# A change to a kernel

A Trainium2 kernel in raw Bass. Each change is traced through the code before it is run; then its result is given, and at the end why.

## The inputs

From the reference program:

~~~python
D_MODEL = 1024
BATCH = 1
SEQ = 256
DEPTH = 2
M_HEADS = 4
M_HEAD_DIM = 256
M_WIDTH = M_HEADS * M_HEAD_DIM
M_CHUNK = 128
CONV_WIDTH = 5
ATT_SLOTS = 8
ATT_HEAD_DIM = 64
ATT_PATTERNS = ((128, 1), (512, 4), (2048, 16))
N_PATTERNS = 3
ATT_HEADS = ATT_SLOTS * N_PATTERNS
ATT_WIDTH = ATT_HEADS * ATT_HEAD_DIM
ATT_OUT = ATT_SLOTS * ATT_HEAD_DIM
D_FF = -(-8 * D_MODEL // (3 * 256)) * 256
DN_ALPHA = (2 * DEPTH) ** 0.25
DN_BETA = (8 * DEPTH) ** -0.25
LN_EPS = 1e-5
NEG = -1e30
IN_SECTIONS = (2 * M_WIDTH, M_WIDTH, M_WIDTH, 4 * M_HEADS, 3 * ATT_WIDTH, 2 * D_MODEL)
N_IN = sum(IN_SECTIONS)
SSM_HEAD_DIM = 64
SSM_HEADS = D_MODEL // SSM_HEAD_DIM
SSM_WIDTH = SSM_HEADS * SSM_HEAD_DIM
SSM_GROUPS = 2
SSM_STATE = 128
SSM_CONV = 7
SSM_CHUNK = 128
ATTN_HEAD_DIM = 64
ATTN_HEADS = D_MODEL // ATTN_HEAD_DIM
ATTN_KV_HEADS = ATTN_HEADS // 4
ATTN_WIDTH = ATTN_HEADS * ATTN_HEAD_DIM
KV_WIDTH = ATTN_KV_HEADS * ATTN_HEAD_DIM
WINDOW = 128
ATTN_BLOCK = 128
def setup_inputs(seed=0):
    out = dict(first_inputs(seed))
    for name, value in second_inputs(seed + 1).items():
        if name != "x":
            out[name + "_2"] = value
    return out
def setup_inputs(seed=0):
    import zlib
    import numpy as np
    out = dict(_drawn_inputs(seed))
    spreads = {}
    factors = {'conv_w': 3.649,
     'conv_b': 64.0,
     'gn_w': 32.603,
     'b_ada': 3.549,
     'conv_b_2': 3.745,
     'attn_sink_2': 8.0,
     'ffn_conv_b_2': 8.0}
    for name, (base, spread) in spreads.items():
        noise = np.random.default_rng([zlib.crc32(name.encode()), seed]).standard_normal(out[name].shape)
        drawn = base * np.exp(spread * noise) if base else spread * noise
        out[name] = __import__('jax').numpy.asarray(drawn.astype(out[name].dtype))
    for name, factor in factors.items():
        out[name] = (out[name] * factor).astype(out[name].dtype)
    return out
~~~

## The kernel

This version passes the check below. Parts that the changes do not touch are left out, as marked.

~~~python
from contextlib import ExitStack
import math
import numpy as np
import concourse.bass as bass
from concourse import mybir
F32 = mybir.dt.float32
F32R = mybir.dt.float32r
ACT = mybir.ActivationFunctionType
ALU = mybir.AluOpType
AX = mybir.AxisListType.X
P = 128
T = 256
TT = T // P
D = 1024
KT = D // P
DEPTH = 2
# ... lines 17 to 20 left out
FP = FT // 2
# ... lines 22 to 30 left out
SPLIT = 2
HALF = CHUNK // 2
AHEAD = SPLIT
KB = 1024
# ... lines 35 to 40 stand in the diff
V_GN = V_CB + 2 * KT
V_LN1G, V_LN1B, V_LN2G, V_LN2B = (V_GN + KT * n for n in range(1, 5))
V_QS = V_LN2B + KT
V_END = V_QS + NPAT * SLOTS // 2
# ... lines 45 to 48 left out
def due(chunks, step):
    def until(n):
        return n + (AHEAD - 1 if chunks[n][0] in PROMPT else AHEAD) if n >= 0 else AHEAD - 1
    n = chunks.index(step)
    return range(until(n - 1) + 1, until(n) + 1)
def interleave(cover, steps):
    out, done = [], 0
    for n, c in enumerate(cover):
        out.append(c)
        want = (n + 1) * len(steps) // len(cover)
        out += steps[done:want]
        done = want
    return out
# ... lines 62 to 65 left out
def plan_first():
# ... lines 67 to 69 left out
        for slot, kind in ((0, "ml_scores"), (1, "ml_weigh"), (2, "ml_values"), (3, "ml_centre"), (5, "ml_turn")):
# ... lines 71 to 74 left out
    plan = [("u", 0)]
# ... lines 76 to 122 left out
def first_block(nc, ctx, A, hT, k):
    def sb(name, shape, dtype=F32):
        return ctx.enter_context(nc.sbuf_tensor(name, shape, dtype))
    def sem(name):
        return ctx.enter_context(nc.semaphore(name))
    ones_d, ident, eps, one = k["ones_d"], k["ident"], k["eps"], k["one"]
    vsum = k["vsum"]
    PB, MB = k["PB"], k["MB"]
# ... lines 131 to 146 left out
    def column(name, shape, at):
        return nc.alloc_sbuf_tensor_at(name, shape, F32, offset=k["ones1_at"] + at)
# ... lines 149 to 162 left out
    def place(name, shape, at, dtype=F32):
        shift = 0 if at < 60 else 128 if name.startswith("uP") else 512 if at >= 76 else 0
        return nc.alloc_sbuf_tensor_at(name, shape, dtype, offset=area + at * KB + shift)
# ... lines 166 to 186 left out
    W = place("W", [P, 2, 3 * T], 76)
# ... lines 188 to 190 left out
    S = place("S", [P, 2, 2, 2 * T], 76)
# ... lines 192 to 196 left out
    sq = place("sq", [P, KT, T], 92)
# ... lines 198 to 202 left out
    s_used = sem("weights_used")
# ... lines 204 to 275 left out
        kind, N = step
        return kind, N, *divmod(N, COUNT1[kind])
    def held(l, i):
        step = ("w2", FP * l - 1) if i == 0 else ("wo", 4 * l + 3)
# ... lines 280 to 283 left out
        return (kind, N) in HELD1 or kind == "wa" and N % 4 == 3
# ... lines 285 to 292 left out
        kind, N, l, i = local(step)
# ... lines 294 to 304 left out
    def subtract(eng, step, half):
# ... lines 306 to 310 left out
    PIECES = [(0, 0, 0, T), (0, 1, P, T), (1, 0, 0, P), (1, 1, 0, T)]
    PLACE = [0, T, T + P, 2 * T]
# ... lines 313 to 338 left out
    k.update(place=place, cen=cen, sq=sq, rstd=rstd, lnv=lnv, fold=fold, vecs=vecs, zc=zc, await_raw=await_raw,
             load_raw=load_raw, load_gates=load_gates, round_first=round_first, rest_first=rest_first,
             modulations=(s_ada, len(ADAS)), products=(s_used, 2 * len(MAIN1)), last_var=(s_var, 2 * DEPTH),
             s_scaled=s_scaled, turned=(s_hm, MH * DEPTH))
# ... lines 343 to 357 left out
    def tensor(pe):
        def split(step, half):
            pe.wait_ge(s_lo_dve, rests(step, half))
            return part(w_hi, step, half), part(w_lo, step, half)
# ... lines 362 to 371 left out
        def project(step, x, parts=None):
# ... lines 373 to 381 left out
        def project_first(step, x, ready, idle=0):
# ... lines 383 to 406 left out
        def attention_scores(l, n):
            pair, j = divmod(n, 2)
# ... lines 409 to 431 left out
        def attention_values(l, n):
            pair, j = divmod(n, 2)
# ... lines 434 to 449 left out
        for step in PLAN1:
# ... lines 451 to 597 left out
    def scalar(act):
# ... lines 599 to 606 left out
        def round_weights(n, halves=(0, 1)):
            if n >= len(MAIN1):
                return
            step = MAIN1[n]
            c = CHUNKS1.index(step)
            act.wait_ge(s_landed[c % RING], 16 * (c // RING + 1))
            for half in halves:
                if n >= SPLIT:
                    act.wait_ge(s_used, 2 * (n - SPLIT) + half + 1)
                act.activation(part(w_hi, step, half), raw_half(step, half), ACT.Copy).then_inc(s_hi, 1)
        for step in PLAN1:
# ... lines 618 to 720 left out
            elif kind == "att_v":
                pair, j = divmod(i, 2)
# ... lines 723 to 762 left out
    def vector(dve):
# ... lines 764 to 784 left out
        def rest_weights(n, halves=(0, 1)):
            if n < len(MAIN1):
                first = CHUNKS1.index(MAIN1[n - 1]) + 1 if n else 0
                for c in range(first, CHUNKS1.index(MAIN1[n])) if 1 in halves else ():
                    modulate(CHUNKS1[c])
                for half in halves:
                    subtract(dve, MAIN1[n], half)
# ... lines 792 to 800 left out
        for step in PLAN1:
# ... lines 802 to 842 left out
            elif kind == "gate_rows":
# ... lines 844 to 851 left out
                dve.tensor_tensor(gsrc[:], gate[:, 0::2, :], fcum[:], ALU.subtract).then_inc(s_rows, 1)
# ... lines 853 to 857 left out
                dve.tensor_tensor(rows[:, :, 1, :], rows[:, :, 0, :], fcum[:], ALU.subtract).then_inc(s_rows, 1)
# ... lines 859 to 893 left out
            elif kind == "ml_centre":
# ... lines 895 to 915 left out
                for tt in range(TT):
                    ins = dve.scalar_tensor_tensor(out=htok[:, N % 2, tt, :], in0=MB[2 + tt][:, 0:MD],
                                                   scalar=scale[:, tt, 0:1], in1=htok[:, N % 2, tt, :],
                                                   op0=ALU.mult, op1=ALU.add).then_inc(s_mcen, 1)
# ... lines 920 to 922 left out
            elif kind in ("o_take", "gbr_take"):
# ... lines 924 to 926 left out
                if kind == "o_take":
                    dve.wait_ge(s_hm, N + 1)
                    dve.scalar_tensor_tensor(out=hm[:, 2 * i:2 * i + 2, :], in0=th[:], scalar=1.0,
                                             in1=hm[:, 2 * i:2 * i + 2, :], op0=ALU.add, op1=ALU.mult).then_inc(s_hp, 1)
                    dve.wait_ge(s_hp, N + 1)
                else:
                    dve.tensor_scalar(gab[:, 2 * i:2 * i + 2, :], th[:], 1.0, 0.5, ALU.add, ALU.mult).then_inc(s_thu, 1)
# ... lines 934 to 941 left out
            elif kind == "att_s":
                b = i % 2
                pair, j = divmod(i, 2)
# ... lines 945 to 964 left out
            elif kind == "att_v":
                pair, j = divmod(i, 2)
                dve.wait_ge(s_oh, N + 1)
                hi, lo = (o[:, pair, :].rearrange("p (a j b) -> p j a b", j=2, b=2)[:, j] for o in (o_hi, o_lo))
                dve.tensor_tensor(lo, MB[2][:, 0:P].rearrange("p (a b) -> p a b", b=2), hi.bitcast(F32),
                                  ALU.subtract).then_inc(s_o, 1)
# ... lines 971 to 974 left out
            elif kind == "wb" and i == 0:
# ... lines 976 to 984 left out
                dve.tensor_tensor(mix_lo[:, 0:4, :], mix[:, 0:4, :], mix_hi[:, 0:4, :].bitcast(F32),
                                  ALU.subtract).then_inc(s_ml, 1)
# ... lines 987 to 993 left out
            elif kind == "wa":
                b = result(step)
                pair = slice(2 * i, 2 * i + 2)
                link(dve.tensor_tensor(sth[i % 2][:], halves(PB[b][:]), gab[:, pair, :], ALU.mult))
                dve.tensor_tensor(mix[:, pair, :], mix[:, pair, :], sth[i % 2][:], ALU.add).then_inc(s_mix, 1)
                dve.wait_ge(s_mix, 6 * l + 3 + i)
                dve.wait_ge(s_mh, 3 * l + i)
                dve.tensor_tensor(mix_lo[:, pair, :], mix[:, pair, :], mix_hi[:, pair, :].bitcast(F32),
                                  ALU.subtract).then_inc(s_ml, 1)
# ... lines 1003 to 1005 left out
            elif kind == "wo":
                b = result(step)
                for half in range(2):
                    kt = 2 * i + half
                    dve.scalar_tensor_tensor(out=hT[:, kt, :], in0=PB[b][:, half * T:(half + 1) * T],
                                             scalar=mod[:, 2 * KT + kt:2 * KT + kt + 1], in1=hT[:, kt, :],
                                             op0=ALU.mult, op1=ALU.add).then_inc(s_pre, 1)
                dve.wait_ge(s_pre, 16 * l + 2 * i + 2)
            elif kind == "ln":
                if i == 1:
                    for kt in range(KT):
# ... lines 1017 to 1020 left out
                        dve.scalar_tensor_tensor(out=hT[:, kt, :], in0=MB[kt // 2][:, kt % 2 * T:(kt % 2 + 1) * T],
                                                 scalar=mod[:, 5 * KT + kt:5 * KT + kt + 1], in1=hT[:, kt, :],
                                                 op0=ALU.mult, op1=ALU.add).then_inc(s_pre, 1)
                    dve.wait_ge(s_pre, 16 * l + 2 * KT)
                dve.wait_ge(s_mean, N + 1)
                for n in range(4):
                    part = slice(2 * n, 2 * n + 2)
                    mean = NB[i][0][:, 0:T].rearrange("p (o t) -> p o t", o=1).to_broadcast([P, 2, T])
                    dve.tensor_tensor(cen[:, part, :], hT[:, part, :], mean, ALU.subtract).then_inc(s_cen, 1)
# ... lines 1030 to 1050 left out
            elif kind == "w3":
# ... lines 1052 to 1058 left out
                dve.tensor_tensor(hid_lo[:, 2 * i:2 * i + 2, :], hf[:], hid_hi[:, 2 * i:2 * i + 2, :].bitcast(F32),
                                  ALU.subtract).then_inc(s_hid, 1)
# ... lines 1061 to 1071 left out
SH, SP, SG, SN = 16, 64, 2, 128
TAPS2, TAPS_FF = 7, 3
XBC = 12
# ... lines 1075 to 1081 left out
V2_D = V2_CB + XBC
V2_SN = V2_D + KT
V2_N2 = V2_SN + KT
V2_FW = V2_N2 + KT
V2_FB = V2_FW + TAPS_FF * FT
# ... lines 1087 to 1105 stand in the diff
            plan += [("wg", i), ("wu", i)]
        if i >= 1:
            plan += [("wd", i - 1)]
    return plan + [("add", 0)]
WEIGHTED2 = ("xbc", "ak2", "av2", "aq2", "z", "wo2", "wg", "wu", "wd")
PLAN2 = [(kind, COUNT2[kind] * l + i) for l in range(DEPTH) for kind, i in plan_second()]
CHUNKS2 = [s for s in PLAN2 if s[0] in WEIGHTED2]
MAIN2 = [s for s in CHUNKS2 if s[0] != "xbc"]
HELD2 = [("wd", FP * l + FP - 1) for l in range(DEPTH - 1)]
ROTATED2 = [s for s in PLAN2 if s[0] in WEIGHTED2 and s[0] not in ("wo2", "wd") or s[0] in ("group_norm", "rms") and s[1] % 2 == 0]
ROTATED2.append(("rms", 2 * DEPTH))
RAW0 = len(CHUNKS1) % RING
ENDS = {"hi": 2 * len(MAIN1), "lo_dve": 2 * len(MAIN1), "used": 2 * len(MAIN1), "u": 16 * DEPTH, "uf": 16 * DEPTH,
        "uh": 16 * DEPTH, "hid": DEPTH * FP, "hidh": DEPTH * FP, "hf": DEPTH * FP, "th": DEPTH * FP, "zc": 8 * DEPTH,
        "cacc": 8 * DEPTH, "asc": 2 * SLOTS * DEPTH, "am": SLOTS * DEPTH, "ae": SLOTS * DEPTH, "an": SLOTS * DEPTH, "at": 2 * SLOTS * DEPTH, "pt": 2 * SLOTS * DEPTH, "av": 2 * SLOTS * DEPTH,
        "o": SLOTS * DEPTH, "oh": SLOTS * DEPTH, "var": 2 * DEPTH, "rstd": 2 * DEPTH, "small": 32, "one": DEPTH,
        "gw_hi": DEPTH, "gw_lo": DEPTH, "pre": 16 * DEPTH}
# ... lines 1123 to 1127 left out
def second_block(nc, ctx, A, hT, k):
    def sb(name, shape, dtype=F32):
        at = free[0]
        free[0] = at + -(-4 * math.prod(shape[1:]) // 32) * 32
        return nc.alloc_sbuf_tensor_at(name, shape, dtype, offset=at)
    def parked(name, shape):
        at = spare[0]
        spare[0] = at + -(-4 * math.prod(shape[1:]) // 32) * 32
        return nc.alloc_sbuf_tensor_at(name, shape, F32, offset=at)
    def sem(name):
        return ctx.enter_context(nc.semaphore(name))
    ones_d, ones_g, ident, eps, one = k["ones_d"], k["ones_m"], k["ident"], k["eps2"], k["one"]
    free, spare = [k["base"]], [k["cact_at"]]
    PB, MB = k["PB"], k["MB"]
    raw, w_hi, w_lo, u_hi, u_lo, weights_at = (k[n] for n in ("raw", "w_hi", "w_lo", "u_hi", "u_lo", "weights_at"))
    vec = parked("vec2", [P, DEPTH, V2_END])
    wdt = parked("wdt", [P, DEPTH, KT, 2 * SH])
    alog = parked("alog", [SH, DEPTH, 2])
    bdt = parked("bdt", [2 * SH, DEPTH])
# ... lines 1147 to 1153 stand in the diff
    zc = sb("zc2", [P, 2, 2, T + 2 * pad])
    zf = sb("zf", [P, 2, 2, T + 2 * padf])
    cacc = sb("cacc2", [P, 2, T])
    cth = sb("cth2", [P, 2, T])
    aexp = sb("aexp", [SH, 2])
    cols = nc.alloc_sbuf_tensor_at("cols", [P, 2, TT, 2, SH], F32, offset=k["ones1_at"])
    band = sb("band", [P, AH, 3 * P])
    mx = sb("mx2", [P, ABUF, 2, 2])
# ... lines 1162 to 1168 stand in the diff
    xbc = place("xbc", [P, XBC, T], 0)
# ... lines 1170 to 1183 stand in the diff
    kT = place("kT2", [P, KV, T], 74)
    vA = place("vA2", [P, TT, KV * 64], 78)
    sq = place("sq2", [P, KT, T], 0)
    grs = place("grs", [P, SG, T], 8)
# ... lines 1188 to 1191 left out
    S = place("S2", [P, ABUF, 2, 2, T], 12)
# ... lines 1193 to 1200 left out
     s_at, s_pt, s_av, s_o, s_oh, s_var, s_rstd, s_small, s_landed, s_dve, s_act, s_one16, s_dw_hi, s_dw_lo, s_x) = (
# ... lines 1202 to 1217 left out
    s_ach = sem("decay_rows_rounded")
    s_acl = sem("decay_rows_rest")
# ... lines 1220 to 1223 left out
    s_cbm = sem("cb_masked")
    s_xt = sem("x_turned")
    s_xtok = sem("x_tokens_ready")
    s_bc = sem("decay_spread")
    s_ex = sem("decay_exponents_ready")
    s_ee = sem("decay_exps_ready")
    s_w = sem("ssd_weights_ready")
    s_y = sem("ssd_values_done")
    s_yT = sem("ssd_output_ready")
    s_zth = sem("z_tanh_ready")
    s_zs = sem("z_silu_ready")
    s_yg = sem("ssd_gated")
    s_ysq = sem("ssd_squares_ready")
# ... lines 1237 to 1241 left out
    s_q = sem("queries_ready")
# ... lines 1243 to 1245 left out
    PIECES = [(0, 0, 0, T), (0, 1, P, T), (1, 0, 0, P), (1, 1, 0, T)]
    PLACE = [0, T, T + P, 2 * T]
    def local(step):
        kind, N = step
        return kind, N, *divmod(N, COUNT2[kind])
    def held(l, i):
# ... lines 1252 to 1258 stand in the diff
        return 2 * CHUNKS2.index(step) + 2
    def rests(step, half):
        return 2 * MAIN2.index(step) + half + 1
    def raw_half(step, half):
        return raw[:, slot2(CHUNKS2.index(step)), half * HALF:(half + 1) * HALF]
    def part(w, step, half):
        return w[:, MAIN2.index(step) % SPLIT, half * HALF:(half + 1) * HALF]
    def subtract(eng, step, half):
        eng.wait_ge(s_hi, ENDS["hi"] + 2 * MAIN2.index(step) + half + 1)
        eng.tensor_tensor(part(w_lo, step, half), raw_half(step, half), part(w_hi, step, half).bitcast(F32),
                          ALU.subtract).then_inc(s_lo_dve, 1)
# ... lines 1270 to 1272 left out
        kind, N, l, i = local(step)
# ... lines 1274 to 1277 left out
    def sync(sp):
# ... lines 1279 to 1284 left out
        for c in range(len(CHUNKS2)):
# ... lines 1286 to 1297 left out
            if CHUNKS2[c][0] == "wg" and CHUNKS2[c][1] in [FP * l + 2 for l in range(DEPTH - 1)]:
                sp.wait_ge(s_o, ENDS["o"] + SH // 2 * (CHUNKS2[c][1] // FP + 1))
# ... lines 1300 to 1304 left out
    def tensor(pe):
        def split(step, half):
            pe.wait_ge(s_lo_dve, ENDS["lo_dve"] + rests(step, half))
            return part(w_hi, step, half), part(w_lo, step, half)
# ... lines 1309 to 1361 left out
        def accumulate(step, banks, x, tile, first, last, halves=(0, 1)):
# ... lines 1363 to 1385 left out
        def sum_squares(out, norm, pair):
            pe.wait_ge(s_sq, 4 * (norm - 1) + pair + 1)
# ... lines 1388 to 1390 left out
        def attention_scores(l, n):
            kv, j = divmod(n, 2)
            U = PAIRS * l + n
            if n == 0:
                pe.wait_ge(s_q, 4 * l + 4)
# ... lines 1396 to 1406 left out
        def attention_turn(l, n):
            U = PAIRS * l + n
            pe.wait_ge(s_an, ENDS["an"] + U + 1)
            if n == 0:
                pe.wait_ge(s_yrs, SG * l + SG)
# ... lines 1412 to 1430 left out
        for step in PLAN2:
# ... lines 1432 to 1476 left out
            elif kind == "cb":
                pe.wait_ge(s_xbc, 6 * l + 2)
                for g in range(SG):
                    for s in range(TT):
                        m = pe.matmul(MB[g][:, s * T:(s + 1) * T], xbc[:, KT + g, s * P:(s + 1) * P],
                                      xbc[:, KT + SG + g, :], start=True, stop=True)
                m.then_inc(s_cb, 1)
            elif kind == "x_turn":
# ... lines 1485 to 1487 left out
                if i >= 2:
                    pe.wait_ge(s_xtok, N - 1)
                tt, t0 = i // 2, i % 2 * 4
# ... lines 1491 to 1517 stand in the diff
                if N == 0:
                    pe.wait_ge(s_const, 5)
                for n in range(4):
                    m = pe.matmul(out[:, 0:T], ones_g[:], sq[:, 4 * i + n, :], start=n == 0, stop=n == 3)
# ... lines 1522 to 1534 stand in the diff
                    pe.wait_ge(s_o, ENDS["o"] + KT * l + 2 * (i - 4) + 2)
                if i == 7:
                    accumulate_last(step, PB, (o_hi, o_lo), 2 * (i % 4), 2 * l + 1)
                else:
                    accumulate(("wo2", N), PB, (y_hi, y_lo) if i < 4 else (o_hi, o_lo), 2 * (i % 4), i == 0, False,
                               (0,) if kind == "wo2" else (1,))
# ... lines 1541 to 1550 left out
    def scalar(act):
# ... lines 1552 to 1559 left out
        def round_weights(n, halves=(0, 1)):
            if n >= len(CHUNKS2) or CHUNKS2[n] not in MAIN2:
                return
            act.wait_ge(s_landed[slot2(n)], landed2(n))
            main = MAIN2.index(CHUNKS2[n])
            for half in halves:
                if main >= SPLIT:
                    act.wait_ge(s_used, ENDS["used"] + done(MAIN2[main - SPLIT]) - 1 + half)
                else:
                    act.wait_ge(*k["products"])
                act.activation(part(w_hi, CHUNKS2[n], half), raw_half(CHUNKS2[n], half), ACT.Copy).then_inc(s_hi, 1)
# ... lines 1571 to 1576 left out
        for step in PLAN2:
# ... lines 1578 to 1581 left out
            if kind == "rms":
                act.preload_act_table_set(LOG_EXP)
                if N == 0:
                    shift = k["vecs"][:, DEPTH - 1, V_LN2B:V_LN2B + KT]
                    for kt in range(KT):
                        act.wait_ge(k["s_scaled"], kt + 1)
                        act.activation(sqn[:, kt, :], k["cen"][:, kt, :], ACT.Square, bias=shift[:, kt:kt + 1]).then_inc(s_sq0, 1)
                for n in range(4) if N else ():
                    act.wait_ge(s_x, ENDS["pre"] + 4 * (N - 1) + n + 1)
                    act.activation(sqn[:, 2 * n:2 * n + 2, :], hT[:, 2 * n:2 * n + 2, :], ACT.Square).then_inc(s_sq, 1)
                for n in held(l, i) if N else ():
                    round_weights(n, (0,))
# ... lines 1594 to 1596 left out
                act.activation(rstd[:], lnv[:], ACT.Exp, scale=-0.5).then_inc(s_rstd, 1)
                for n in range(4):
                    act.wait_ge(s_uf, ENDS["uf"] + 8 * N + 2 * n + 2)
                    act.activation(u_hi[:, 2 * n:2 * n + 2, :], uf[:, 2 * n:2 * n + 2, :], ACT.Copy)\
                       .then_inc(s_uh, 2)
                for n in held(l, i) if N else ():
# ... lines 1603 to 1609 stand in the diff
                act.wait_ge(s_dtb, l + 1)
                for d in range(2):
                    act.dma_start(dtr[:, d, :], dflat[SH * d:SH * (d + 1), :]).then_inc(s_dtd, 16)
            elif kind == "dt_rows":
                act.wait_ge(s_dtd, 32 * l + 32)
                act.preload_act_table_set(LOG_EXP)
                link(act.activation(aexp[:], alog[:, l], ACT.Exp))
                link(act.activation(spl[:], dtr[:], ACT.Abs))
                link(act.activation(spl[:], spl[:], ACT.Exp, scale=-1.0))
                act.activation(spl[:], spl[:], ACT.Ln, bias=one[0:SH, :]).then_inc(s_sp, 1)
            elif kind == "xbc":
                b, n = result(step), 6 * l + XBC_ORDER.index(i)
                if n >= 2:
# ... lines 1623 to 1628 stand in the diff
                b = result(step)
                act.wait_ge(s_cbm, l + 1)
                for half in range(2):
                    for lo in (0, 64):
                        ins = act.activation(kT[lo:lo + 64, half::2, :], halves(PB[b][64 * half:64 * half + 64, :]),
                                             ACT.Copy)
                ins.then_inc(s_k, 1)
            elif kind == "av2":
                b = result(step)
                act.activation(vA[:], halves(PB[b][:]), ACT.Copy).then_inc(s_v, 1)
            elif kind == "aq2":
                b = result(step)
                dst = qT[:, 2 * i:2 * i + 2, :].rearrange("p a (j t) -> p (a j) t", t=P)[:, :, ::-1]
                act.activation(dst, PB[b][:].rearrange("p (a t) -> p a t", t=P), ACT.Copy, scale=0.125)\
                   .then_inc(s_q, 1)
            elif kind == "z":
                b = result(step)
                if i < 2:
                    act.wait_ge(s_xbc, 6 * l + 6)
                if N >= 2:
# ... lines 1649 to 1664 stand in the diff
                    act.preload_act_table_set(LOG_EXP)
                out = PB[turn(step)] if i == 0 else MB[2]
                link(act.activation(grs[:, i, :], out[:, 0:T], ACT.Ln, bias=eps[:, 0:1]))
                act.activation(grs[:, i, :], grs[:, i, :], ACT.Exp, scale=-0.5).then_inc(s_yrs, 1)
                for n in range(2):
                    pair = slice(4 * i + 2 * n, 4 * i + 2 * n + 2)
                    act.wait_ge(s_yf, 2 * N + n + 1)
                    act.activation(y_hi[:, pair, :], yT[:, pair, :], ACT.Copy).then_inc(s_yh, 1)
            elif kind == "att2_t":
                for odd in range(2):
# ... lines 1675 to 1677 left out
                    act.activation(PT[:, odd].rearrange("p a b -> p (a b)"), MB[2 + odd][:], ACT.Copy).then_inc(s_pt, 1)
            elif kind == "att2_v":
                kv, j = divmod(i, 2)
                act.wait_ge(s_av, ENDS["av"] + 2 * N + 2)
                act.activation(o_hi[:, 2 * kv:2 * kv + 2, j * P:(j + 1) * P][:, :, ::-1],
                               halves(MB[2][:, 0:2 * P]), ACT.Copy).then_inc(s_oh, 1)
# ... lines 1684 to 1692 left out
            elif kind == "wg":
# ... lines 1694 to 1697 left out
                act.activation(zf[:, i % 2, :, padf:padf + T], halves(PB[b][:]), ACT.Copy).then_inc(s_zf, 1)
            elif kind == "wu":
# ... lines 1700 to 1702 left out
                act.activation(hid_hi[:, 2 * i:2 * i + 2, :], hf[:], ACT.Copy).then_inc(s_hidh, 1)
    def vector(dve):
# ... lines 1705 to 1726 left out
        def rest_weights(n, halves=(0, 1)):
            if n < len(CHUNKS2) and CHUNKS2[n] in MAIN2:
                for half in halves:
                    subtract(dve, CHUNKS2[n], half)
        dve.wait_ge(s_small, ENDS["small"] + 80)
        for step in PLAN2:
# ... lines 1733 to 1736 left out
            if kind == "rms":
# ... lines 1738 to 1741 left out
                for n in range(5):
# ... lines 1743 to 1747 left out
                    if n:
                        pair = slice(2 * n - 2, 2 * n)
                        dve.wait_ge(s_uh, ENDS["uh"] + 8 * N + 2 * n)
                        dve.tensor_tensor(u_lo[:, pair, :], uf[:, pair, :], u_hi[:, pair, :].bitcast(F32),
                                          ALU.subtract).then_inc(s_u, 2)
# ... lines 1753 to 1755 left out
                if N == 0:
# ... lines 1757 to 1761 left out
                    dve.memset(ones_g[:], 1.0 * SG / D).then_inc(s_const, 1)
                    dve.wait_ge(s_const, 5)
                if i == 0:
                    dve.wait_ge(s_dw_hi, ENDS["gw_hi"] + l + 1)
# ... lines 1766 to 1771 stand in the diff
                dve.wait_ge(s_dtd, 32 * l + 32)
                dve.wait_ge(s_sp, l + 1)
                link(dve.scalar_tensor_tensor(out=dtr[:], in0=dtr[:], scalar=0.0, in1=spl[:], op0=ALU.max, op1=ALU.add))
# ... lines 1775 to 1781 stand in the diff
            elif kind == "dt_columns":
# ... lines 1783 to 1793 stand in the diff
                dve.wait_ge(s_tri, 16 * l + 16)
                for g in range(SG):
                    for (d, s, t0, t1), at in zip(PIECES, PLACE):
                        ins = dve.tensor_tensor(cbm[:, g, at:at + t1 - t0], MB[g][:, s * T + t0:s * T + t1],
                                                tri[:, at:at + t1 - t0], ALU.mult)
                ins.then_inc(s_cbm, 1)
                dve.wait_ge(s_cbm, l + 1)
            elif kind == "z":
                dve.wait_ge(s_zth, N + 1)
                b = turn(step)
                dve.scalar_tensor_tensor(out=zs[:, 2 * i:2 * i + 2, :], in0=sth[i % 2][:], scalar=1.0,
                                         in1=two(PB[b][:]), op0=ALU.add, op1=ALU.mult).then_inc(s_zs, 1)
            elif kind == "x_turn":
                if i == 0:
                    dve.wait_ge(s_col, l + 1)
                dve.wait_ge(s_xt, N + 1)
                for d in range(2):
                    to = xtok[d][:, i // 2, i % 2 * 512:i % 2 * 512 + 512].rearrange("p (h c) -> p h c", c=SP)
                    dt = cols[:, 1, i // 2, d, i % 2 * 8:i % 2 * 8 + 8].rearrange("p (h o) -> p h o", o=1)
# ... lines 1813 to 1841 stand in the diff
                for n in range(2):
                    for kt in range(4 * i + 2 * n, 4 * i + 2 * n + 2):
                        ins = dve.scalar_tensor_tensor(out=yT[:, kt, :], in0=yT[:, kt, :], scalar=column(l, V2_SN + kt),
                                                       in1=grs[:, i, :], op0=ALU.mult, op1=ALU.mult)
                    ins.then_inc(s_yf, 1)
                for n in range(2):
                    pair = slice(4 * i + 2 * n, 4 * i + 2 * n + 2)
                    dve.wait_ge(s_yh, 2 * N + n + 1)
                    dve.tensor_tensor(y_lo[:, pair, :], yT[:, pair, :], y_hi[:, pair, :].bitcast(F32),
                                      ALU.subtract).then_inc(s_yn, 1)
            elif kind == "att2_s":
# ... lines 1853 to 1856 left out
                if i >= ABUF:
                    dve.wait_ge(s_at, ENDS["at"] + 2 * (N - ABUF) + 2)
# ... lines 1859 to 1868 left out
                dve.tensor_tensor(es[:, b], sink, mx[:, b], ALU.subtract).then_inc(s_am, 1)
# ... lines 1870 to 1879 left out
            elif kind == "att2_v":
# ... lines 1881 to 1883 left out
                dve.tensor_tensor(lo, two(MB[2][:, 0:2 * P]), hi.bitcast(F32), ALU.subtract).then_inc(s_o, 1)
# ... lines 1885 to 1896 left out
            elif kind == "wu":
# ... lines 1898 to 1905 left out
                dve.tensor_tensor(hid_lo[:, 2 * i:2 * i + 2, :], hf[:], hid_hi[:, 2 * i:2 * i + 2, :].bitcast(F32),
                                  ALU.subtract).then_inc(s_hid, 1)
# ... lines 1908 to 1918 left out
    k.update(last_bank=PB[ROTATED2.index(("rms", 2 * DEPTH)) % BANKS], sqn=sqn, y=uf, rstd2=rstd, lnv2=lnv, final=final, s_sq=s_sq)
    return {"sync": sync, "tensor": tensor, "scalar": scalar, "vector": vector, "gpsimd": gpsimd}
def epilogue(nc, ctx, A, hT, k):
    def sem(name):
        return ctx.enter_context(nc.semaphore(name))
    sq, y, rstd, lnv, w = k["sqn"], k["y"], k["rstd2"], k["lnv2"], k["final"]
    s_y, s_out = sem("final_ready"), sem("output_stored")
# ... lines 1926 to 1928 left out
    def sync(sp):
        for n in range(4):
            sp.wait_ge(s_y, 2 * n + 2)
# ... lines 1932 to 1939 left out
    def scalar(act):
        act.preload_act_table_set(LOG_EXP)
        for n in range(4):
            act.wait_ge(s_x, added + n + 1)
            act.activation(sq[:, 2 * n:2 * n + 2, :], hT[:, 2 * n:2 * n + 2, :], ACT.Square).then_inc(s_sq, 1)
# ... lines 1945 to 1948 left out
        act.activation(rstd[:], lnv[:], ACT.Exp, scale=-0.5).then_inc(s_rstd, 1)
    def vector(dve):
        dve.wait_ge(s_rstd, ENDS["rstd"] + norms + 1)
        for kt in range(KT):
            dve.scalar_tensor_tensor(out=y[:, kt, :], in0=hT[:, kt, :], scalar=w[:, kt:kt + 1], in1=rstd[:],
                                     op0=ALU.mult, op1=ALU.mult).then_inc(s_y, 1)
# ... lines 1955 to 1957 left out
def prologue(nc, ctx, A, hT, k):
    def sem(name):
        return ctx.enter_context(nc.semaphore(name))
    place, cen, sq, rstd, lnv, fold, vecs, zc = (
# ... lines 1962 to 1974 left out
    s_w = [sem(f"x_weights_landed{i}") for i in range(KT)]
    s_row, s_rowc, s_rowd = sem("bias_row_projected"), sem("bias_row_copied"), sem("bias_row_stored")
    psum = k["PB"]
    k.update(s_rowc=s_rowc, s_rowd=s_rowd, bias_row=bias_row)
    def sync(sp):
        sp.dma_start(x[:], A["xT"]).then_inc(s_x, 16)
        sp.dma_start(c[:], A["c"].to_broadcast([P, D])).then_inc(s_c, 16)
        sp.dma_start(vecs[:], A["vec1"]).then_inc(s_in, 16)
        sp.dma_start(k["ident"][:], A["ident"]).then_inc(s_in, 16)
# ... lines 1984 to 1986 left out
        for i in range(KT):
            if i == KT // 2:
                k["load_raw"](sp, 0)
            sp.dma_start(w[:, i, :], A["first_ada"][i]).then_inc(s_w[i], 16)
# ... lines 1991 to 2005 left out
    def scalar(act):
# ... lines 2007 to 2009 left out
        for n in range(2):
            act.wait_ge(s_cen, n + 1)
            act.activation(sq[:, 4 * n:4 * n + 4, :], cen[:, 4 * n:4 * n + 4, :], ACT.Square).then_inc(s_sq, 1)
# ... lines 2013 to 2017 left out
        act.activation(rstd[:], lnv[:], ACT.Exp, scale=-0.5).then_inc(s_rstd, 1)
        k["round_first"](act)
        act.wait_ge(s_row, 1)
        act.activation(bias_row[:], psum[2][0:AH, :], ACT.Copy).then_inc(s_rowc, 1)
    def vector(dve):
        pad = TAPS1 // 2
        dve.memset(k["ones_d"][:], 1.0 / D).then_inc(s_const, 1)
        dve.memset(k["ones_m"][:], 1.0 / MD).then_inc(s_const, 1)
        dve.memset(k["vsum"][:], 1.0).then_inc(s_const, 1)
        dve.memset(k["one"][:], 1.0).then_inc(s_const, 1)
# ... lines 2028 to 2034 left out
        for n in range(2):
            part = slice(4 * n, 4 * n + 4)
            mean = psum[0][:, 0:T].rearrange("p (o t) -> p o t", o=1).to_broadcast([P, 4, T])
            dve.tensor_tensor(cen[:, part, :], x[:, part, :], mean, ALU.subtract).then_inc(s_cen, 1)
        dve.wait_ge(s_cen, 2)
        dve.wait_ge(s_c, 17)
        for i in range(KT):
            dve.wait_ge(s_w[i], 16)
# ... lines 2043 to 2051 left out
        dve.tensor_tensor(fold[:, 1, :], dots[:, 0:KT], vecs[:, 0, V_ADA:V_ADA + KT], ALU.add).then_inc(s_dve, 1)
        dve.scalar_tensor_tensor(out=fold[:, 0, :], in0=dots[:, KT:2 * KT], scalar=1.0,
                                 in1=vecs[:, 0, V_ADA + KT:V_ADA + 2 * KT], op0=ALU.add, op1=ALU.add).then_inc(s_dve, 1)
# ... lines 2055 to 2062 left out
        def sb(name, shape, dtype=F32):
            return ctx.enter_context(nc.sbuf_tensor(name, shape, dtype))
# ... lines 2065 to 2069 left out
        k["MB"] = [ctx.enter_context(nc.psum_tensor(f"mixed{i}", [P, 2 * T], F32)) for i in range(4)]
# ... lines 2071 to 2111 left out
def columns(w, width=PAIR):
    layers, r, cols = w.shape
    w = w.reshape(layers, r // P, P, cols // width, width // P, P).transpose(0, 3, 2, 4, 1, 5)
    return w.reshape(layers, cols // width, P, r // P * width)
def rows_of(w, tiles=2):
    layers, r, cols = w.shape
# ... lines 2118 to 2204 left out
~~~

## The check

Each version is built for the chip and then run in the instruction-level simulator with its race detector on. The run must end, and the outputs must be finite and agree with the reference within bounds. A version can fail by a data race, a semaphore race, a deadlock, NaN or inf, wrong values, a read of memory that it has not written, or a refusal by the build. The simulator fills memory that was never written with NaN and refuses most reads of bytes that still belong to an earlier tile.

## Change 1, to the kernel above

~~~diff
--- before.py
+++ after.py
@@ -35,6 +35,7 @@
 TURN, VALUES = 2, 3
 ABUF = 3
 BANKS = 4
+WBUF = 4
 LOG_EXP = "natural_log_exp_and_others"
 V_ADA, V_NEXT, V_CW = 0, 6 * KT, 8 * KT
 V_CB = V_CW + TAPS1 * 2 * KT
@@ -1087,19 +1088,20 @@
 V2_SINK = V2_FB + FT
 V2_END = V2_SINK + AH
 PAIRS = AH // 2
-ATT2 = """s0 a0 e0 g b0 s1 p0 a1 e1 b1 s2 p1 t0 a2 e2 v0 b2 s3 p2 t1 a3 e3 v1 s4 p3 t2 b3 e4 v2 s5 p4 t3 a4 e5 v3
-s6 p5 t4 b4 e6 v4 s7 p6 t5 a5 e7 v5 p7 t6 b5 v6 a6 t7 b6 v7 a7""".split()
+SSD = """z0 z1 x0 x1 z2 x2 x3 D0 D1 W0 W1 z3 V0 D2 D3 W2 W3 k0 Y0 V1 D4 D5 W4 W5 l0 Y1 V2 D6 D7 W6 W7 q0 Y2 V3 D8 D9 W8 W9 q1 Y3
+V4 D10 D11 W10 W11 G q2 Y4 V5 D12 D13 W12 W13 q3 Y5 V6 D14 D15 W14 W15 a0 Y6 b0""".split()
+ATT2 = """V7 s0 a1 Y7 e0 s1 b1 p0 g e1 s2 p1 t0 a2 e2 v0 s3 p2 t1 b2 e3 v1 s4 p3 t2 a3 e4 v2 s5 p4 t3 b3 e5 v3 s6 p5 t4 a4 e6 v4
+s7 p6 t5 b4 a5 e7 v5 p7 t6 b5 a6 v6 t7 b6 v7 a7""".split()
 COUNT2 = {"rms": 2, "dt": 1, "dt_rows": 1, "xbc": XBC // 2, "dt_columns": 1, "cb": 1, "ak2": 1, "av2": 1, "aq2": 4, "z": 4,
-          "x_turn": 4, "ssd": SH + VALUES, "group_norm": 2, "att2_s": PAIRS, "att2_e": PAIRS, "att2_p": PAIRS, "att2_t": PAIRS, "att2_v": PAIRS, "wo2": 8, "wo2_rest": 8,
+          "x_turn": 4, "ssd_decay": SH, "ssd_weights": SH, "ssd_values": SH // 2, "ssd_gate": SH // 2, "group_norm": 2, "att2_s": PAIRS, "att2_e": PAIRS, "att2_p": PAIRS, "att2_t": PAIRS, "att2_v": PAIRS, "wo2": 8, "wo2_rest": 8,
           "wg": FP, "wu": FP, "wd": FP, "add": 1}
 def plan_second():
     plan = [("rms", 0), ("xbc", 4), ("dt", 0), ("xbc", 5), ("dt_rows", 0), ("xbc", 0), ("cb", 0)]
     plan += [("xbc", 1), ("dt_columns", 0), ("xbc", 2), ("xbc", 3)]
-    ssd = [("x_turn", i) for i in range(4)] + [("ssd", i) for i in range(SH + VALUES)]
-    plan += interleave([("z", i) for i in range(4)] + [("ak2", 0), ("av2", 0)] + [("aq2", i) for i in range(4)], ssd)
-    plan.insert(plan.index(("ssd", 11)) + 1, ("group_norm", 0))
-    kinds = {"s": "att2_s", "e": "att2_e", "p": "att2_p", "t": "att2_t", "v": "att2_v", "a": "wo2", "b": "wo2_rest"}
-    plan += [("group_norm", 1) if word == "g" else (kinds[word[0]], int(word[1:])) for word in ATT2]
+    kinds = {"z": "z", "x": "x_turn", "D": "ssd_decay", "W": "ssd_weights", "V": "ssd_values", "Y": "ssd_gate", "k": "ak2",
+             "l": "av2", "q": "aq2", "s": "att2_s", "e": "att2_e", "p": "att2_p", "t": "att2_t", "v": "att2_v",
+             "a": "wo2", "b": "wo2_rest"}
+    plan += [("group_norm", "Gg".index(word)) if word in "Gg" else (kinds[word[0]], int(word[1:])) for word in SSD + ATT2]
     plan += [("rms", 1)]
     for i in range(FP + 1):
         if i < FP:
@@ -1147,7 +1149,6 @@
     final = parked("final_weight", [P, KT])
     wdt_hi = sb("wdt_hi", [P, KT, 2 * SH], F32R)
     wdt_lo = sb("wdt_lo", [P, KT, 2 * SH], F32R)
-    rstd_at = free[0]
     rstd = sb("rstd2", [P, T])
     lnv = sb("lnv2", [P, T])
     pad, padf = TAPS2 // 2, TAPS_FF // 2
@@ -1162,7 +1163,7 @@
     nmx = sb("nmx2", [P, ABUF, 2, 2])
     es = sb("es", [P, ABUF, 2, 2])
     den = sb("den2", [P, ABUF, 2, 2])
-    sel_r = sb("sel_r", [SH, SH], F32R)
+    sel_r = sb("sel_r", [3 * SH, SH], F32R)
     area = behind(weights_at, free[0], 64)
     def place(name, shape, at, dtype=F32):
         return nc.alloc_sbuf_tensor_at(name, shape, dtype, offset=area + at * KB)
@@ -1170,14 +1171,14 @@
     xtok = [place("xtok_fwd", [P, TT, D], 12), place("xtok_bwd", [P, TT, D], 26)]
     cbm = place("cbm", [P, SG, 3 * T], 20)
     tri = place("tri", [P, 3 * T], 74)
-    W = place("W2", [P, ABUF, 3 * T], 37)
+    W = place("W2", [P, WBUF, 3 * T], 37)
     dtr = place("dtr", [SH, 2, T], 43)
     spl = place("spl", [SH, 2, T], 45)
     dflat = place("dt_flat", [2 * SH, T], 45)
     acum = place("acum", [SH, 2, T], 47)
     one16 = place("one16", [SH, T], 49)
-    ac_hi = place("decay_hi", [SH, 2, T], 34, F32R)
-    ac_lo = nc.alloc_sbuf_tensor_at("decay_lo", [SH, 2, T], F32R, offset=rstd_at)[:]
+    decay = place("decay", [3 * SH, 2, T], 34, F32R)
+    ac_hi, ac_lo = decay[0:SH], decay[2 * SH:3 * SH]
     yT = place("yT", [P, KT, T], 50)
     zs = place("zs", [P, KT, T], 58)
     qT = place("qT2", [P, KT, T], 66)
@@ -1252,7 +1253,10 @@
         return due(CHUNKS2, ("wd", FP * l - 1)) if i == 0 else [CHUNKS2.index(("wu", FP * l))]
     def rounded_at(step):
         later = [("wu", FP * l) for l in range(DEPTH)]
-        return [n for n in due(CHUNKS2, step) if n < len(CHUNKS2) and step not in HELD2 and CHUNKS2[n] not in later]
+        return [n for n in due(CHUNKS2, step) if n < len(CHUNKS2) and step not in HELD2
+                and CHUNKS2[n] not in later and (CHUNKS2[n][0] != "z" or CHUNKS2[n][1] % 4 == 3)]
+    def rounded_behind(l, i):
+        return [CHUNKS2.index(("z", 4 * l + i - 1))] if 1 <= i <= 3 else []
     def column(l, at):
         return vec[:, l, at:at + 1]
     def done(step):
@@ -1491,27 +1495,27 @@
                 for b in range(4):
                     m = pe.transpose(MB[2 + i % 2][:, b * P:(b + 1) * P], xbc[:, t0 + b, tt * P:(tt + 1) * P], ident[:])
                 m.then_inc(s_xt, 1)
-            elif kind == "ssd":
-                if i < SH:
-                    if i == 0:
-                        pe.wait_ge(s_cbm, l + 1)
-                        pe.wait_ge(s_xtok, 4 * l + 4)
-                        pe.wait_ge(s_acl, l + 1)
-                    if i >= 2:
-                        pe.wait_ge(s_ex, SH * l + i - 1)
-                    row = sel_r[:, i:i + 1].to_broadcast([SH, P])
-                    pe.matmul(MB[i % 2][:], row, ac_hi[:, :, :], start=True, stop=False)
-                    pe.matmul(MB[i % 2][:], row, ac_lo, start=False, stop=True).then_inc(s_bc, 1)
-                if i >= VALUES:
-                    h = i - VALUES
-                    pe.wait_ge(s_w, SH * l + h + 1)
-                    if h % 2 == 0 and h >= 4:
-                        pe.wait_ge(s_yT, KT * l + h // 2 - 1)
-                    for n, ((d, s, t0, t1), at) in enumerate(zip(PIECES, PLACE)):
-                        m = pe.matmul(MB[2 + h // 2 % 2][64 * (h % 2):64 * (h % 2) + 64, t0:t1],
-                                      xtok[d][:, s, h * SP:(h + 1) * SP], W[:, h % ABUF, at:at + t1 - t0],
+            elif kind == "ssd_values":
+                if i == 0:
+                    pe.wait_ge(s_xtok, 4 * l + 4)
+                pe.wait_ge(s_w, SH * l + 2 * i + 2)
+                if i >= 2:
+                    pe.wait_ge(s_yT, KT * l + i - 1)
+                for n, ((d, s, t0, t1), at) in enumerate(zip(PIECES, PLACE)):
+                    for h in (2 * i, 2 * i + 1):
+                        m = pe.matmul(MB[2 + i % 2][64 * (h % 2):64 * (h % 2) + 64, t0:t1],
+                                      xtok[d][:, s, h * SP:(h + 1) * SP], W[:, h % WBUF, at:at + t1 - t0],
                                       start=n == 0, stop=n == 3, skip_group_check=True)
-                    m.then_inc(s_y, 1)
+                        if n == 3:
+                            m.then_inc(s_y, 1)
+            elif kind == "ssd_decay":
+                if i == 0:
+                    pe.wait_ge(s_cbm, l + 1)
+                    pe.wait_ge(s_acl, l + 1)
+                if i >= 2:
+                    pe.wait_ge(s_ex, SH * l + i - 1)
+                pe.matmul(MB[i % 2][:], sel_r[:, i:i + 1].to_broadcast([3 * SH, P]), decay[:, :, :],
+                          start=True, stop=True).then_inc(s_bc, 1)
             elif kind == "group_norm":
                 out = bank(step) if i == 0 else MB[2]
                 pe.wait_ge(s_ysq, 4 * N + 4)
@@ -1522,13 +1526,15 @@
                 m.then_inc(s_yvar, 1)
             elif kind == "att2_s":
                 if i == 0:
-                    pe.wait_ge(s_yT, KT * l + KT)
+                    pe.wait_ge(s_ex, SH * l + SH)
                 attention_scores(l, i)
             elif kind == "att2_t":
                 attention_turn(l, i)
             elif kind == "att2_v":
                 attention_values(l, i)
             elif kind in ("wo2", "wo2_rest"):
+                if kind == "wo2" and i == 0:
+                    pe.wait_ge(s_q, 4 * l + 4)
                 if kind == "wo2" and i < 4:
                     pe.wait_ge(s_yn, 4 * l + i + 1)
                 if kind == "wo2" and i >= 4:
@@ -1603,7 +1609,8 @@
                     round_weights(n, (1,))
                 if N == 0:
                     act.wait_ge(s_small, ENDS["small"] + 80)
-                    act.activation(sel_r[:], ident[0:SH, 0:SH], ACT.Copy).then_inc(s_ach, 1)
+                    act.activation(sel_r[0:2 * SH, :], ident[0:2 * SH, 0:SH], ACT.Copy)
+                    act.activation(sel_r[2 * SH:3 * SH, :], ident[2 * SH:3 * SH, 2 * SH:3 * SH], ACT.Copy).then_inc(s_ach, 1)
                 if i == 0:
                     act.activation(wdt_hi[:], wdt[:, l], ACT.Copy).then_inc(s_dw_hi, 1)
             elif kind == "dt":
@@ -1623,6 +1630,8 @@
                     act.wait_ge(s_xbc, n - 1)
                 centre_tap(sth[n % 2], b, l, V2_CW + pad * XBC + 2 * i, V2_CB + 2 * i)
                 act.activation(zc[:, n % 2, :, pad:pad + T], halves(PB[b][:]), ACT.Copy).then_inc(s_zc, 1)
+                for c in rounded_behind(l, i):
+                    round_weights(c)
                 act.wait_ge(s_cacc, ENDS["cacc"] + n + 1)
                 act.activation(xbc[:, 2 * i:2 * i + 2, :], sth[n % 2][:], ACT.Silu).then_inc(s_xbc, 1)
             elif kind == "ak2":
@@ -1649,16 +1658,15 @@
                     act.wait_ge(s_zs, N - 1)
                 act.activation(sth[i % 2][:], halves(PB[b][:]), ACT.Tanh, scale=0.5).then_inc(s_zth, 1)
             elif kind == "dt_columns":
+                act.wait_ge(s_one16, ENDS["one"] + 2 * l + 2)
                 act.wait_ge(s_ac, l + 1)
-                act.activation(ac_hi[:], acum[:], ACT.Copy).then_inc(s_ach, 1)
-            elif kind == "ssd":
-                if i < SH:
-                    act.wait_ge(s_ex, SH * l + i + 1)
-                    act.activation(W[:, i % ABUF, :], W[:, i % ABUF, :], ACT.Exp).then_inc(s_ee, 1)
-                if i > VALUES and i % 2 == 0:
-                    pair = (i - 4) // 2
-                    act.wait_ge(s_yg, KT * l + pair + 1)
-                    act.activation(sq[:, pair, :], yT[:, pair, :], ACT.Square).then_inc(s_ysq, 1)
+                act.activation(ac_hi, acum[:], ACT.Copy).then_inc(s_ach, 1)
+            elif kind == "ssd_decay":
+                act.wait_ge(s_ex, SH * l + i + 1)
+                act.activation(W[:, i % WBUF, :], W[:, i % WBUF, :], ACT.Exp).then_inc(s_ee, 1)
+            elif kind == "ssd_gate":
+                act.wait_ge(s_yg, KT * l + i + 1)
+                act.activation(sq[:, i, :], yT[:, i, :], ACT.Square).then_inc(s_ysq, 1)
             elif kind == "group_norm":
                 act.wait_ge(s_yvar, N + 1)
                 if i == 0:
@@ -1766,6 +1774,7 @@
                     dve.tensor_tensor(wdt_lo[:], wdt[:, l], wdt_hi[:].bitcast(F32), ALU.subtract).then_inc(s_dw_lo, 1)
             elif kind == "dt":
                 dve.memset(one16[:], 1.0).then_inc(s_one16, 1)
+                dve.memset(decay[:, :, :].bitcast(F32), 0.0).then_inc(s_one16, 1)
                 dve.wait_ge(s_dt, l + 1)
                 dve.tensor_scalar(dflat[:], MB[1][0:2 * SH, 0:T], bdt[:, l:l + 1], None, ALU.add).then_inc(s_dtb, 1)
             elif kind == "dt_rows":
@@ -1775,7 +1784,7 @@
                 for d in range(2):
                     ins = dve.tensor_scalar(spl[:, d, :], dtr[:, d, :], aexp[:, d:d + 1], -1.0, ALU.mult, ALU.mult)
                 link(ins)
-                dve.wait_ge(s_one16, ENDS["one"] + l + 1)
+                dve.wait_ge(s_one16, ENDS["one"] + 2 * l + 2)
                 for d, way in ((0, slice(None)), (1, slice(None, None, -1))):
                     ins = dve.tensor_tensor_scan(acum[:, d, way], one16[:], spl[:, d, way], 0.0, ALU.mult, ALU.add)
                 ins.then_inc(s_ac, 1)
@@ -1783,11 +1792,13 @@
                 dve.wait_ge(s_colt, l + 1)
                 dve.tensor_copy(cols[:].rearrange("p a b c d -> p (a b c d)"), MB[3][:, 0:8 * SH]).then_inc(s_col, 1)
                 dve.wait_ge(s_ach, l + 2)
-                dve.tensor_tensor(ac_lo, acum[:], ac_hi[:].bitcast(F32), ALU.subtract).then_inc(s_acl, 1)
+                dve.tensor_tensor(ac_lo, acum[:], ac_hi.bitcast(F32), ALU.subtract).then_inc(s_acl, 1)
             elif kind == "xbc":
                 n = 6 * l + XBC_ORDER.index(i)
                 dve.wait_ge(s_zc, ENDS["zc"] + n + 1)
                 convolve(l, sth[n % 2], zc[:, n % 2], V2_CW, 2 * i, TAPS2, XBC).then_inc(s_cacc, 1)
+                for c in rounded_behind(l, i):
+                    rest_weights(c)
                 dve.wait_ge(s_cacc, ENDS["cacc"] + n + 1)
             elif kind == "cb":
                 dve.wait_ge(s_cb, l + 1)
@@ -1813,29 +1824,26 @@
                     ins = dve.tensor_tensor(to, MB[2 + i % 2][:].rearrange("p (h c) -> p h c", c=SP),
                                             dt.to_broadcast([P, 8, SP]), ALU.mult)
                 ins.then_inc(s_xtok, 1)
-            elif kind == "ssd":
-                if i < SH:
-                    dve.wait_ge(s_bc, SH * l + i + 1)
-                    if i >= ABUF:
-                        dve.wait_ge(s_y, SH * l + i - ABUF + 1)
-                    for (d, s, t0, t1), at in zip(PIECES, PLACE):
-                        ins = dve.tensor_scalar(W[:, i % ABUF, at:at + t1 - t0], MB[i % 2][:, d * T + t0:d * T + t1],
-                                                cols[:, 0, s, d, i:i + 1], 0.0, ALU.subtract, ALU.min)
-                    ins.then_inc(s_ex, 1)
-                if 1 <= i <= SH:
-                    h = i - 1
-                    dve.wait_ge(s_ee, SH * l + h + 1)
-                    w = W[:, h % ABUF, :]
-                    dve.tensor_tensor(w, w, cbm[:, h // (SH // SG), :], ALU.mult).then_inc(s_w, 1)
-                if i > VALUES and i % 2 == 0:
-                    pair = (i - 4) // 2
-                    dve.wait_ge(s_y, SH * l + 2 * pair + 2)
-                    dve.scalar_tensor_tensor(out=yT[:, pair, :], in0=xbc[:, pair, :], scalar=column(l, V2_D + pair),
-                                             in1=MB[2 + pair % 2][:, 0:T], op0=ALU.mult, op1=ALU.add).then_inc(s_yT, 1)
-                    dve.wait_ge(s_yT, KT * l + pair + 1)
-                    dve.wait_ge(s_zs, 4 * l + pair // 2 + 1)
-                    dve.scalar_tensor_tensor(out=yT[:, pair, :], in0=zs[:, pair, :], scalar=0.5, in1=yT[:, pair, :],
-                                             op0=ALU.mult, op1=ALU.mult).then_inc(s_yg, 1)
+            elif kind == "ssd_decay":
+                dve.wait_ge(s_bc, SH * l + i + 1)
+                if i >= WBUF:
+                    dve.wait_ge(s_y, SH * l + 2 * ((i - WBUF) // 2) + 2)
+                for (d, s, t0, t1), at in zip(PIECES, PLACE):
+                    ins = dve.tensor_scalar(W[:, i % WBUF, at:at + t1 - t0], MB[i % 2][:, d * T + t0:d * T + t1],
+                                            cols[:, 0, s, d, i:i + 1], 0.0, ALU.subtract, ALU.min)
+                ins.then_inc(s_ex, 1)
+            elif kind == "ssd_weights":
+                dve.wait_ge(s_ee, SH * l + i + 1)
+                w = W[:, i % WBUF, :]
+                dve.tensor_tensor(w, w, cbm[:, i // (SH // SG), :], ALU.mult).then_inc(s_w, 1)
+            elif kind == "ssd_gate":
+                dve.wait_ge(s_y, SH * l + 2 * i + 2)
+                dve.scalar_tensor_tensor(out=yT[:, i, :], in0=xbc[:, i, :], scalar=column(l, V2_D + i),
+                                         in1=MB[2 + i % 2][:, 0:T], op0=ALU.mult, op1=ALU.add).then_inc(s_yT, 1)
+                dve.wait_ge(s_yT, KT * l + i + 1)
+                dve.wait_ge(s_zs, 4 * l + i // 2 + 1)
+                dve.scalar_tensor_tensor(out=yT[:, i, :], in0=zs[:, i, :], scalar=0.5, in1=yT[:, i, :],
+                                         op0=ALU.mult, op1=ALU.mult).then_inc(s_yg, 1)
             elif kind == "group_norm":
                 dve.wait_ge(s_yg, 4 * N + 4)
                 dve.wait_ge(s_yrs, N + 1)
~~~

### Trace

**Step 1. The diff in order.**
- `WBUF = 4` is new.
- The `SSD` and `ATT2` schedules replace `interleave`; `ssd` splits into `ssd_decay`, `ssd_weights`, `ssd_values`, `ssd_gate`.
- `rstd_at` goes; `sel_r` becomes `[3*SH, SH]`.
- `W` gets four slots; `decay` `[48,2,T]` at 34 holds `ac_hi` and `ac_lo`.
- `rounded_at` drops z0 to z2; `rounded_behind` rounds them at xbc1 to xbc3.
- PE: pair-wise values, one decay matmul, `att2_s` waits `s_ex`, wo2 0 waits `s_q`.
- ACT: two `sel_r` copies, an extra `s_one16` wait, split kinds.
- DVE: a memset of `decay` with a second `s_one16` increment, split kinds.

**Step 2. Space of W.** One slot is 3*256*4 = 3 KiB, so W covers 37 to 49 KiB. `one16` starts at 49 and `yT` at 50. Slot 3 is 46 to 49, over the top of `spl` (45-47) and all of `acum` (47-49). Can D3 overwrite `acum` while it is read? ACT reads it into `ac_hi` (`s_ach`) and DVE waits `s_ach, l + 2`. DVE reads it for `ac_lo`, then increments `s_acl`. The PE column turns are covered by DVE's `s_colt` wait. PE D0 waits `s_acl` and DVE D3 waits `s_bc`, so every printed read precedes. In layer 1, DVE writes `dflat` only after Y7 has waited `s_y` 16, so slot readers are gone. ACT's `spl` and the `dtr` DMA follow `s_dtb`.

**Step 3. `decay` and `sel_r`.** Does K = 48 read unwritten partitions 16-31? `dve.memset(decay[:, :, :].bitcast(F32), 0.0)` writes all 48 each layer. In `sel_r`, rows 0-31 are `ident[0:32, 0:16]` (identity, then zeros) and rows 32-47 are the diagonal block at 32. Column i therefore picks hi row i and lo row 32+i, giving the same sum as two matmuls. The output is 128 x 512 fp32, one bank, as the Trainium skill's PSUM page requires. Operands start at partitions 0 and 32; the two SBUF inputs of the `ac_lo` subtract both start in quadrant 0, so the VectorE page's hang condition does not arise. The memset writes through an F32 view bytes later consumed as F32R; the Trainium skill does not say whether the build tests the producer's type. Zero is exact in either type.

**Step 4. Order of those writes.** `s_one16` now grows by two per layer. Layer 0 waits DEPTH+2, layer 1 DEPTH+4, both in DVE `dt_rows` and ACT `dt_columns`; the old `l + 1` wait is changed with it. `ac_hi` follows the memset by that wait, and so does `ac_lo` through DVE's own. `s_ach` still gets one from `sel_r` (second copy, on ACT's FIFO) and one per layer, matching `l + 2`. The layer-1 memset follows DVE's sixteenth `s_bc` wait. Other tenants at 34-36 KiB, if any, are in omitted lines.

**Step 5. Weight rounding.** Chunk order is xbc4, 5, 0, 1, 2, 3, z0..z3, k, l, q0..q3, wo2: unchanged. Is `s_hi` monotone? z0, z1, z2 go at xbc1, 2, 3; z3 goes through `due` at z1 or z2, then k. Yes. Does z2 at xbc3 deadlock? ACT waits `s_used` of z0, which PE does directly after xbc3. PE z0 needs the rest from DVE xbc1 and the bank of xbc0, four rotations back and already copied. ACT's zc copy for xbc3 was issued before the wait. DVE issues `convolve` before `rest_weights`, so `s_cacc` does not hang on it. PE x_turn needs the later Silu but stands after z0 and z1. No cycle.

**Step 6. SSD loop by hand.** PE runs D0 D1 z3 V0 D2 D3 k0 V1 D4.
- D2 waits `s_ex` 1 (D0 read MB[0]).
- V0 waits `s_xtok` 4 and `s_w` 2; W0, W1 precede it.
- DVE D4 waits `s_y` 2*0+2 = 2: V0 frees slots 0 and 1. D6 waits 4 (V1), D14 waits 12 (V5); each V stands earlier in the plan.
- V2 waits `s_yT` 1 (Y0); V7 waits 6 (Y5), so the reader of MB[3] is done.
- Y6 waits `s_y` 14 (V6).

In V, the pair interleaves partitions 0-63 and 64-127 of one bank, each with `start=n == 0`. Could one start clear the other's bits? The PSUM page puts the zero region at bank × quadrants written, and the halves share none. The n = 0 piece spans all T columns. The increments come in order, at n == 3 for each head.

**Step 7. Gate and norms.** `sq` (0-8) overlies `xbc`. ACT writes `sq[:, i]` after `s_yg`, which follows DVE's read of `xbc[:, i]`; the x_turn reads were waited through `s_xt`. G stands after Y3 and needs `s_ysq` 4. The small g stands after Y7 and needs 8. MB[2] for g was read by Y6, before that.

**Step 8. wo2 0 moved ahead of s0.** It fills the PB banks. The last rotated users are q1, G, q2, q3. The new `pe.wait_ge(s_q, 4 * l + 4)` follows ACT's reads of all four in FIFO order; `s_yn` also follows G's logarithm. z's readers were freed by earlier rotation. `s_yn` counts 1 and 2 come from G, 3 and 4 from g, which precedes a2 and a3. a4 needs `s_o` 2 (v1), a7 needs 8 (v7); both stand earlier. Every a precedes its b and no other chunk falls between, so `s_used` stays in order. Where the rounding is called around a and b is left out.

**Step 9. Attention starts before Y7.** The `s_yT` wait is gone, replaced by `s_ex, SH * l + SH`. That frees MB[0] and MB[1] after D15. If scores used MB[2] or MB[3] this would race with Y6's read of MB[2] or Y7's read of MB[3]; the score lines are omitted, but the t steps and g own MB[2] and MB[3]. S slot 0 (12-16) overlies `xtok_fwd`, read by V7. DVE writes S from the scores matmuls, and those follow V7 on PE, where the TensorE page has matmuls completing in program order. S slot 2 (20-24) overlies `cbm`, last read by DVE in W15. t0 needs MB[3] free: `s_yrs` follows g's `s_ysq` 8, hence Y7. s3 waits `s_at` of t0, which precedes it in the plan.

**Step 10. Weighing.** No printed line yields a race, cycle or wrong count. The riskiest new access is slot 3 of W over `acum`, closed by `pe.wait_ge(s_acl, l + 1)` and DVE's `s_bc` wait. What remains open is the F32 memset feeding an F32R operand, and omitted placements and bank users around the earlier attention start. The forecast is a pass.

Verdict before the run: it passes the check (chance of passing: 75 in 100).

### Result

The version passed the check. It also gave the right result on a Trainium2 chip.

## Why change 1 passed

A near version failed with a data race:

~~~text
PsumBankConflict: PSUM bank conflict (core 0): PE WRITE(projected1) and the earlier Activation READ(projected1) both use PSUM bank 1, partitions 0-31, and nothing orders them: the earlier instruction is Activation instruction #910 and engine PE is only synchronized with Activation instructions through #908.
Prior Instruction I-18839 : ACT Activation wait:S[weights_used]>=372 out=[dt.float32@qT2_132_set+1663:[[2048, 128], [128, 4], [-1, 128]]] in=[dt.float32@projected1_set:[[512, 128], [1, 512]], 0, 0.125, 0] func=ActivationFunctionType.Copy  update:S[queries_ready]++1
[cut]
~~~

From that version to this one:

~~~diff
--- before.py
+++ after.py
@@ -1254,5 +1254,8 @@
     def rounded_at(step):
         later = [("wu", FP * l) for l in range(DEPTH)]
-        return [n for n in due(CHUNKS2, step) if n < len(CHUNKS2) and step not in HELD2 and CHUNKS2[n] not in later]
+        return [n for n in due(CHUNKS2, step) if n < len(CHUNKS2) and step not in HELD2
+                and CHUNKS2[n] not in later and (CHUNKS2[n][0] != "z" or CHUNKS2[n][1] % 4 == 3)]
+    def rounded_behind(l, i):
+        return [CHUNKS2.index(("z", 4 * l + i - 1))] if 1 <= i <= 3 else []
     def column(l, at):
         return vec[:, l, at:at + 1]
@@ -1531,4 +1534,6 @@
                 attention_values(l, i)
             elif kind in ("wo2", "wo2_rest"):
+                if kind == "wo2" and i == 0:
+                    pe.wait_ge(s_q, 4 * l + 4)
                 if kind == "wo2" and i < 4:
                     pe.wait_ge(s_yn, 4 * l + i + 1)
@@ -1626,4 +1631,6 @@
                 centre_tap(sth[n % 2], b, l, V2_CW + pad * XBC + 2 * i, V2_CB + 2 * i)
                 act.activation(zc[:, n % 2, :, pad:pad + T], halves(PB[b][:]), ACT.Copy).then_inc(s_zc, 1)
+                for c in rounded_behind(l, i):
+                    round_weights(c)
                 act.wait_ge(s_cacc, ENDS["cacc"] + n + 1)
                 act.activation(xbc[:, 2 * i:2 * i + 2, :], sth[n % 2][:], ACT.Silu).then_inc(s_xbc, 1)
@@ -1791,4 +1798,6 @@
                 dve.wait_ge(s_zc, ENDS["zc"] + n + 1)
                 convolve(l, sth[n % 2], zc[:, n % 2], V2_CW, 2 * i, TAPS2, XBC).then_inc(s_cacc, 1)
+                for c in rounded_behind(l, i):
+                    rest_weights(c)
                 dve.wait_ge(s_cacc, ENDS["cacc"] + n + 1)
             elif kind == "cb":
~~~

The place most easily broken is the first output projection, `wo2` 0, which now follows q3 closely and refills the four PB banks. The last four rotated users are q1, G, q2 and q3. Its wait on `s_yn` reaches ACT only as far as `group_norm` 0, which stands before q2 and q3 in `SSD`, so it says nothing about their reads. A later edge, V6's wait on `s_w` through W13 and `s_ee`, reaches ACT's exponential of D13, which follows q2's read but still precedes q3's.

The near version shows this. The prior instruction, Activation #910, writes `qT2` at offset 1663 = 3*512 + 127, which is `aq2` 3. It reads projected1, and PE was ordered with Activation only through #908. The cut message does not print the PE instruction; it is likely a matmul of `wo2` 0.

The line that differs and supplies the missing edge is `pe.wait_ge(s_q, 4 * l + 4)`: the fourth increment of `s_q` in a layer is carried by that very copy. ACT is strict FIFO, so q2's read is covered too. The other differing lines, which move the rounding of z0 to z2, do not order q3 with PE.

The rule comes from the message and the Trainium skill's PSUM page: two engines on one bank and quadrant must be ordered. That page makes an overlap a hardware error. This version was right on the chip; the near version's chip run is not shown.

The trace in hindsight. Step 8 decided it: it named q1, G, q2 and q3 as the last users of the PB banks and closed the reuse with the `s_q` wait, the edge whose absence the near version reports. Step 10 ranked slot 3 of `W` over `acum` as riskiest; no run shown tests that one alone. The pass settles step 3's doubt about the F32 memset feeding the F32R `decay`: the build accepts it. Steps 4, 8 and 9 rested partly on omitted lines: other tenants at 34 KiB, where the rounding is called, and the banks of the attention scores. The pass shows that none of these breaks this schedule.

To carry over. When a schedule change moves a matmul closer behind earlier users of a rotating PSUM bank, list the last user of each bank and check that a wait on PE covers that user's read, since a wait tied to an earlier step of the reading engine does not.
